# A change to a kernel

A Trainium2 kernel in raw Bass. Each change is traced through the code before it is run; then its result is given, and at the end why.

## The inputs

From the reference program:

~~~python
D_MODEL = 1024
BATCH = 1
SEQ = 256
DEPTH = 2
A_HEADS = 4
A_KEY_DIM = 128
A_VAL_DIM = 128
A_KEY_WIDTH = A_HEADS * A_KEY_DIM
A_WIDTH = A_HEADS * A_VAL_DIM
HGRN_CHUNK = 64
B_WIDTH = D_MODEL - A_WIDTH
B_BLOCKS = 8
B_BLOCK_DIM = B_WIDTH // B_BLOCKS
B_CONV = 4
RG_C = 8.0
C_HEADS = 16
C_HEAD_DIM = D_MODEL // C_HEADS
Q_BLOCK = 128
D_FF = 2816
FFN_CONV = 3
EPS = 1e-6
N_EVEN = (DEPTH + 1) // 2
N_ODD = DEPTH // 2
EVEN_SIZES = (A_KEY_WIDTH, A_KEY_WIDTH, A_WIDTH, A_WIDTH, B_WIDTH, B_WIDTH)
EVEN_IN = sum(EVEN_SIZES)
ODD_SIZES = (D_MODEL, D_MODEL, D_MODEL, C_HEADS)
ODD_IN = sum(ODD_SIZES)
N_MIXERS = 2
N_EVEN_2 = (DEPTH + 1) // 2
N_ODD_2 = DEPTH // 2
MLA_HEADS = 16
QK_NOPE = 64
QK_ROPE = 32
V_DIM = 64
Q_LORA = 384
KV_LORA = 256
MLA_IN = Q_LORA + KV_LORA + QK_ROPE
ROPE_THETA = 10000.0
NEG_INF = -1e30
S5_GROUP = 16
S5_GROUPS = D_MODEL // S5_GROUP
S5_STATE = 64
DT_MIN = 0.001
DT_MAX = 0.1
N_EXPERTS = 8
TOP_K = 2
D_FF_EXPERT = 3584
def setup_inputs(seed=0):
    out = dict(first_inputs(seed))
    for name, value in second_inputs(seed + 1).items():
        if name != "x":
            out[name + "_2"] = value
    return out
def setup_inputs(seed=0):
    import zlib
    import numpy as np
    out = dict(_drawn_inputs(seed))
    spreads = {}
    factors = {'hgrn_lb_logits': 4.924,
     'rg_ba': 8.0,
     'rg_bx': 8.0,
     'ffn_conv_b': 3.364,
     'mix_norm_2': 2.893,
     'mla_q_norm_2': 8.0,
     'mla_kv_norm_2': 5.224,
     's5_lambda_re_2': 64.0,
     's5_lambda_im_2': 26.824,
     's5_log_dt_2': 39.2,
     's5_b_re_2': 59.384,
     's5_b_im_2': 50.248,
     's5_c_re_2': 29.936,
     's5_c_im_2': 51.24,
     'ffn_norm_2': 3.825}
    for name, (base, spread) in spreads.items():
        noise = np.random.default_rng([zlib.crc32(name.encode()), seed]).standard_normal(out[name].shape)
        drawn = base * np.exp(spread * noise) if base else spread * noise
        out[name] = __import__('jax').numpy.asarray(drawn.astype(out[name].dtype))
    for name, factor in factors.items():
        out[name] = (out[name] * factor).astype(out[name].dtype)
    return out
~~~

## The kernel

This version passes the check below. Parts that the changes do not touch are left out, as marked.

~~~python
from contextlib import ExitStack
import numpy as np
import concourse.bass as bass
from concourse import mybir
P = 128
T = 256
D = 1024
KD = D // P
HEADS = 16
HD = D // HEADS
ROPE = 32
EPS = 1e-6
# ... lines 13 to 20 left out
EXPERTS = 8
# ... lines 22 to 31 left out
RING = 7
TURNS = FE_TILES // RING
ROUNDS = EXPERTS * TURNS
WEIGHTED_AT = 16
RETURN_AT = 16
ZEROED = 16 * (EXPERTS + 3)
CAP = 88
# ... lines 39 to 45 left out
TURN_B = float(np.float32(np.floor((2 * np.pi - TURN_A) * 2.0**21) / 2.0**21))
TURN_C = float(np.float32(2 * np.pi - TURN_A - TURN_B))
INV_TURN = float(np.float32(1 / (2 * np.pi)))
# ... lines 49 to 80 left out
FFN = {"ffn0": FF_TILES, "ffn1": FF_TILES, "ffn2": FF_TILES, "moe": EXPERTS * FE_TILES}
# ... lines 82 to 131 left out
def build_program(nc, a):
    ctx = ExitStack()
    with ctx:
# ... lines 135 to 152 left out
        wr = sb("wr", [P, KD, EXPERTS])
# ... lines 154 to 157 left out
        tiny = sb("tiny", [P, 24, 8])
        idx = sb("idx", [P, 2, 8], mybir.dt.uint32)
        col = sb("col", [P, 32])
        crowded = sb("crowded", [P, 1], mybir.dt.int32)
        pos_i = sb("pos_i", [1, T], mybir.dt.int32)
        rows_in = nc.dram_tensor("rows_in", (EXPERTS * T, D), F32, kind="Internal").ap()
        rows_out = nc.dram_tensor("rows_out", ((EXPERTS + 2) * CAP, D), F32, kind="Internal").ap()
# ... lines 165 to 169 left out
        before = cst[:, CST["before"]:CST["before"] + P]
# ... lines 171 to 195 left out
        def y_sum(d):
            return ps[:, d // 5, d % 5 * CAP:d % 5 * CAP + CAP]
        def pair(f, k):
            return ps[:, 4 + f % 2 * 2 + k, 0:T]
        def gate_up(f, k):
            if f % RING == RING - 1:
                return ps[:, 6, k * CAP:(k + 1) * CAP]
            return ps[:, 4 + f % RING % 2, k * CAP:(k + 1) * CAP]
# ... lines 204 to 250 left out
        moe_loaded = [sem(f"moe_loaded{i}") for i in range(RING)]
        moe_free = sem("moe_free")
        mo = {n: sem("mo_" + n) for n in (
            "sel", "pos", "posm", "flag", "hturned", "htaken", "pick", "gathered", "xready", "place",
# ... lines 255 to 312 left out
        xg = part(12, 3)[:, 0:KD * CAP].rearrange("p (a n) -> p a n", a=KD)
        first_picks = [part(i)[:, 0:2 * CAP].rearrange("p (g n) -> p g n", g=2) for i in (22, 23)]
        ye = part(18, 4)[0:CAP]
        weighted = part(17)[:, 0:2 * CAP].rearrange("p (g n) -> p g n", g=2)
        place = part(23)[0:CAP]
        ysum = part(26, 3)[:, 0:KD * CAP].rearrange("p (a n) -> p a n", a=KD)
# ... lines 319 to 322 left out
        k0T = part(37).rearrange("p (q n) -> p q n", q=KD)
        abar = mixT[:].rearrange("p a n -> p (a n)").rearrange("p (r t c) -> p r t c", r=2, t=S5_TILES)
        aT = proj[:, 8:16].rearrange("p a n -> p (a n)").rearrange("p (r q n) -> p r q n", r=2, q=KD)
        caT = part(12, 8).rearrange("p (r q n) -> p r q n", r=2, q=KD)
        xin = yT[:].rearrange("p a n -> p (a n)").rearrange("p (g d) -> p g d", g=2)
        spare = [part(20, 4), part(28, 4)]
        bexp = mixT[:].rearrange("p a n -> p (a n)").rearrange("p (r t c) -> p r t c", r=2, t=S5_TILES)
        bbar = proj[:, 8:16].rearrange("p a n -> p (a n)").rearrange("p (r t c) -> p r t c", r=2,
                                                                   t=S5_TILES)
        bT = vtok[:].rearrange("p r (q n) -> p r q n", n=P)
        cT = yT[:].rearrange("p a n -> p (a n)").rearrange("p (r q n) -> p r q n", r=2, q=KD)
        DT, LA, ANG, TRN, RED, MAG, SIN, ABS, COS, AR, AI, DEN, GR, GI, PHI, S1, AFULL, MAG2, PHI2 = range(19)
        (LMAX, LD0, LD1, LD2, LSUM, LREC, LB, OML, SPA, SPE, SPL, SPM, SP4, SP8, LG0, LG1, MX0, MX1,
         IX0, IX1, CB0, CB1, GA, GB) = range(24)
        scale_of = {"fox": 1.0, "mla": float(np.float32((HD + ROPE) ** -0.5))}
        at0 = {"fox": 0, "mla": HEADS}
        mix_at = {"fox": KD, "mla": 2 * KD}
        mix0 = {"even_out": 0, "odd_out": KD, "mla_o": 2 * KD}
        tile_slots = [(len(LOADED) - SLOTS + h // 2) % SLOTS for h in range(RING)]
        places = [slots[s][:, h % 2 * (UP + DOWN):(h % 2 + 1) * (UP + DOWN)]
                  for h, s in enumerate(tile_slots)]
        ups, downs = [x[:, 0:UP] for x in places], [x[:, UP:UP + DOWN] for x in places]
        hrow = proj[:, 8:16].rearrange("p a n -> p (a n)").rearrange("p (g d) -> p g d", g=2)
        xl = proj[0:CAP, 16:20].rearrange("p a n -> p (a n)")
        returned = [yT[:, 4:8].rearrange("p a n -> p (a n)"),
                    xbp[:].rearrange("p a n -> p (a n)")[:, 0:D],
                    rgw[:].rearrange("p k j n -> p (k j n)"), part(34, 4)]
        where = part(25)[:, 16:64].rearrange("p (n c) -> p n c", c=8)
        slot_row, back_row = idx[:, 0, 0:4], idx[:, 0, 4:8]
        no_rows = mixT[0:CAP, 0:4].rearrange("p a n -> p (a n)")
        block = ctx.enter_context(nc.Block())
        @block.sync
        def _(sp):
            for g in range(2):
                sp.dma_start(xin[:, g], a["x"][g]).then_inc(x_loaded[g], 16)
            sp.dma_start(cst[:, :], a["cst"]).then_inc(small_loaded, 16)
            sp.dma_start(vec[:, :], a["vec"]).then_inc(small_loaded, 16)
            first = UNIT_TILES // 2 * KD * P
            sp.wait_ge(slot_free, 1)
            sp.dma_start(slots[0][:, 0:first], a["w_even_in"][0, :, 0:first]).then_inc(first_loaded, 16)
            sp.dma_start(slots[0][:, first:], a["w_even_in"][0, :, first:]).then_inc(slot_loaded[0], 16)
            for name in STREAM:
                sizes, u0, w = phase_units(name), UNIT0[name], a["w_" + name]
                def load(u, unit, name=name, sizes=sizes, w=w, u0=u0):
                    sp.wait_ge(slot_free, unit + u0 + 1)
                    sp.dma_start(slots[(u0 + u) % SLOTS][:, 0:sizes[u]],
                                 w[bass.ds(unit, 1), :, 0:sizes[u]].rearrange("o p n -> p (o n)")
                                 ).then_inc(slot_loaded[(u0 + u) % SLOTS], 16)
                fours = len(sizes) // SLOTS if name in FFN and name != "ffn2" else 0
                if fours:
                    with sp.Fori(0, fours) as i:
                        for u in range(SLOTS):
                            load(u, i * SLOTS + u)
                for u in range(fours * SLOTS, len(sizes)):
                    if name == "even_in" and u == 0:
                        continue
                    load(u, u)
                    if name == "ffn2" and u == SLOTS - 1:
                        sp.wait_ge(x_ready, 6 * KD)
                        sp.dma_start(cT, a["s5_cT"]).then_inc(s5_loaded, 16)
                        sp.dma_start(bexp, a["s5_b"]).then_inc(s5_loaded, 16)
                    if name == "even_in" and u == 1:
                        for dst, small in ((rgw[:, :, :, :], "rgw"), (wf[:, :, :], "wf"),
                                           (wr[:, :, :], "wr"), (pos_i[:, :], "positions")):
                            sp.dma_start(dst, a[small]).then_inc(late_loaded, 16)
            def left(s):
                return SLOTS + max(n for n in range(len(LOADED)) if n % SLOTS == s) + 1
            def load_tile(h, unit):
                sp.dma_start(places[h], a["w_moe"][bass.ds(unit, 1), :, :].rearrange(
                                 "o p n -> p (o n)")).then_inc(moe_loaded[h], 16)
            for h in range(RING):
                sp.wait_ge(slot_free, left(tile_slots[h]))
                load_tile(h, h)
            with sp.Fori(1, ROUNDS) as i:
                for h in range(RING):
                    sp.wait_ge(moe_free, i * RING + h + 1)
                    load_tile(h, i * RING + h)
            sp.wait_ge(moe_free, ROUNDS * RING + 1)
            sp.dma_start(places[0][0:1, 0:P], a["w_moe"][0, 0:1, 0:P]).then_inc(moe_loaded[0], 16)
            for g in range(2):
                sp.wait_ge(out_taken, 2 * (g + 1))
                sp.dma_start(a["out"][g], proj[:, 0:8].rearrange("p a n -> p (a n)")[
                    :, g * D:(g + 1) * D]).then_inc(out_stored, 16)
            sp.wait_ge(out_stored, 32)
        @block.gpsimd
        def _(pool):
            pool.memset(ones[:, :], 1.0).then_inc(cleared, 1)
            pool.memset(xbp[:, :, 0:3], 0.0).then_inc(cleared, 1)
            pool.memset(no_rows, 0.0).then_inc(cleared, 1)
            pool.wait_ge(late_loaded, 16 * 4)
            pool.wait_ge(cleared, 3)
            for e in range(EXPERTS):
                pool.dma_start(rows_in[e * T:e * T + CAP, :], no_rows).then_inc(mo["scattered"], 16)
            for e in range(EXPERTS - 1, EXPERTS + 2):
                pool.dma_start(rows_out[e * CAP:(e + 1) * CAP, :], no_rows
                               ).then_inc(mo["scattered"], 16)
            pool.wait_ge(hg["scopied"], 2)
            pool.affine_select(out=sc, in_=sc, pattern=[[0, 16], [1, CHUNK]], base=0,
                               channel_multiplier=-1, compare_op=ALU.is_ge, fill=0.0
                               ).then_inc(hg["masked"], 1)
            pool.wait_ge(mix_ready, KD)
            for b in (0, 2):
                pool.tensor_copy(mask3[:, b * P:(b + 1) * P], mask).then_inc(at["maskmade"], 1)
            pool.memset(mask3[:, P:2 * P], 0.0).then_inc(at["maskmade"], 1)
            def load(e):
                if e > 2:
                    pool.wait_ge(mo["loaded"], 16 * (e - 2))
                n = CAP if e < EXPERTS else 1
                at_ = min(e, EXPERTS - 1) * T
                pool.dma_start(xl[0:n], rows_in[at_:at_ + n, :]).then_inc(mo["loaded"], 16)
            pool.wait_ge(mo["scattered"], ZEROED)
            pool.wait_ge(mo["rows"], 3)
            for n in range(4):
                pool.indirect_dma_start(
                    out=rows_in, out_offset=bass.IndirectOffsetOnAxis(ap=slot_row[:, n:n + 1], axis=0),
                    in_=hrow[:, n // 2], in_offset=None).then_inc(mo["scattered"], 16)
            pool.wait_ge(mo["scattered"], ZEROED + 16 * 4)
            load(2)
            for e in range(EXPERTS - 1):
                if e + 3 <= EXPERTS + 1:
                    pool.wait_ge(mo["gathered"], 2 * (e + 3))
                    load(e + 3)
                pool.wait_ge(mo["yeready"], 2 * e + 2)
                pool.dma_start(rows_out[e * CAP:(e + 1) * CAP, :], ye).then_inc(mo["ystored"], 16)
            pool.wait_ge(mo["ystored"], 16 * (EXPERTS - 1))
            for n in range(4):
                pool.indirect_dma_start(
                    out=returned[n], out_offset=None, in_=rows_out,
                    in_offset=bass.IndirectOffsetOnAxis(ap=back_row[:, n:n + 1], axis=0)
                    ).then_inc(mo["returned"], 16)
            pool.wait_ge(mo["returned"], 16 * 4)
        @block.scalar
        def _(act):
            own = Order(act, act_own)
            def squares(name, src, ready, first, at_=0):
                for c in range(dict(NORMS)[name]):
                    act.wait_ge(ready, first + c + 1)
                    act.activation(sq[:, at_ + c], src[:, c], ACT.Square).then_inc(sq_ready, 1)
            def root(name):
                n = NORM_NO[name]
                act.wait_ge(sum_ready, n + 1)
                if n:
                    act.wait_ge(rstd_ready, n)
                act.activation(rms[:, :], sum_of(name), ACT.Sqrt, bias=EPS,
                               scale=1.0 / (P * dict(NORMS)[name])).then_inc(rms_ready, 1)
            def pre_norm(name):
                squares(name, xT, x_ready, (X_VERSION[name] - 1) * KD)
                root(name)
            def late_norm(name, gain, i0, table=None):
                for c in range(KD):
                    act.wait_ge(x_ready, (X_VERSION[name] - 1) * KD + c + 1)
                    act.activation(hT[:, c], xT[:, c], ACT.Copy, scale=v(gain, i0 + c)
                                   ).then_inc(h_ready, 1)
                    act.activation(sq[:, c], xT[:, c], ACT.Square).then_inc(sq_ready, 1)
                root(name)
                if table:
                    act.activation(stat[:, 0, 0:1], ones[:, 0:1], table)
            def take(phase, i, dst, func=ACT.Copy, **kw):
                n = TILE0[phase] + i
                act.wait_ge(tile_ready, n + 1)
                src = (ps[:, 2 + n % 2, 0:T] if phase == "s5_in" else
                       glu_tile(i) if phase == "s5_glu" else
                       even_tile(i) if phase == "even_in" else work(n))
                act.activation(dst, src, func, **kw).then_inc(tile_taken, 1)
            def post_linear_norm(phase, name):
                for i in range(KD + 1):
# ... lines 489 to 685 left out
            def s5_parameters(k):
# ... lines 687 to 694 left out
                act.activation(s5p[:, COS], s5p[:, ABS], ACT.Sin, scale=-1.0,
                               bias=float(np.pi / 2)).then_inc(s5["trig"], 1)
            def mla():
# ... lines 698 to 705 left out
                act.activation(cos, mag_, ACT.Sin, scale=-1.0, bias=float(np.pi / 2)
# ... lines 707 to 722 left out
            def s5_mixer():
# ... lines 724 to 731 left out
                def sincos(q):
# ... lines 733 to 737 left out
                    act.activation(scs[q % 2], scs[q % 2], ACT.Sin, scale=-TWO_PI_SAFE,
                                   bias=float(np.pi / 2)).then_inc(s5["sincos"], 1)
# ... lines 740 to 792 left out
            def experts_gathered():
                with act.Fori(0, ROUNDS) as i:
                    for j in range(RING):
                        n = i * RING + (FT0["moe"] + j)
                        act.wait_ge(up_ready, 2 * n + 2)
                        act.activation(gbuf[j % 4][:, 0:CAP], gate_up(j, 0), ACT.Silu
                                       ).then_inc(gate_act, 1)
            def experts():
                act.wait_ge(mo["flag"], 1)
                with act.If(act.value_load(crowded[0:1, 0:1], min_val=0, max_val=1) == 1):
# ... lines 803 to 813 left out
                with act.Else():
                    experts_gathered()
                    act.activation(stat[:, 0, 0:1], ones[:, 0:1], ACT.Sqrt)
                    act.wait_ge(moe_free, RING + EXPERTS * FE_TILES)
                    act.activation(ysum[:, 5:8], ps[:, 1, 0:3 * CAP].rearrange("p (a n) -> p a n", a=3),
                                   ACT.Copy).then_inc(mo["yetaken"], 1)
                    act.wait_ge(mo["yturned"], 2 * EXPERTS)
                    act.wait_ge(mo["ystored"], 16 * (EXPERTS - 1))
                    act.activation(ye[:, 512:1024], ps[0:CAP, 7, :], ACT.Copy
# ... lines 823 to 887 left out
        def _(pe):
# ... lines 889 to 922 left out
            def linear(phase, src, ready, first, some=None, ring=WORK, bank0=4):
                tiles, k = LINEAR[phase]
                per = UNIT_TILES if k == KD else tiles
                for i in some or range(tiles):
# ... lines 927 to 938 left out
                    if i % per == per - 1 or i == tiles - 1:
                        pe.wait_ge(tile_ready, n + 1)
                        pe.sem_inc(slot_free, 1)
# ... lines 942 to 952 left out
            def feed_forward(phase):
# ... lines 954 to 1002 left out
                pe.sem_inc(slot_free, 1)
            def dense_seven(phase):
# ... lines 1005 to 1073 left out
                pe.sem_inc(slot_free, 1)
            def hgrn_rglru():
                tiles = LINEAR["even_in"][0]
                def project(i):
# ... lines 1078 to 1091 left out
                    if i % UNIT_TILES == UNIT_TILES - 1 or i == tiles - 1:
                        pe.wait_ge(tile_ready, i + 1)
                        pe.sem_inc(slot_free, 1)
# ... lines 1095 to 1241 left out
            def values(phase, src, k, n0):
                units = len(phase_units(phase))
                for half in range(2):
# ... lines 1245 to 1253 left out
                    if units == 2 or half == 1:
                        pe.wait_ge(at["vtile"], n0 + 2 * half + 2)
                        pe.sem_inc(slot_free, 1)
# ... lines 1257 to 1317 left out
            def s5_mixer():
# ... lines 1319 to 1352 left out
                def glu(i, chunks):
# ... lines 1354 to 1365 left out
                    if chunks[-1] == KD - 1:
                        m.then_inc(tile_ready, 1)
                        if i % UNIT_TILES == UNIT_TILES - 1 or i == 2 * KD - 1:
                            pe.wait_ge(tile_ready, n + 1)
                            pe.sem_inc(slot_free, 1)
                pe.wait_ge(s5["bbar"], 2)
                for n in range(16):
                    r, q = divmod(n, 8)
                    m = pe.transpose(ps[:, 4 + n // 4, (n % 4) * P:(n % 4 + 1) * P],
                                     bbar[:, r, 4 * q:4 * q + 4, :].rearrange("p t c -> p (t c)"),
                                     ident)
                    if n % 4 == 3:
                        m.then_inc(s5["bturned"], 1)
                pe.wait_ge(s5_loaded, 32)
                for r in range(2):
                    for q in range(KD):
                        for j in range(4):
                            k = 32 * j
                            m = pe.matmul(ps[k:k + 32, 1, r * T + q * 32:r * T + q * 32 + 32],
                                          bbar[:, r, 4 * q + j, :], cT[:, r, q, k:k + 32],
                                          start=r == q == 0, stop=True, skip_group_check=True)
                m.then_inc(s5["kernel"], 1)
                pe.wait_ge(s5["astep"], 2)
                for n in range(16):
                    r, q = divmod(n, 8)
                    if n % 4 == 0:
                        pe.wait_ge(s5["btaken"], n // 4 + 1)
                    m = pe.transpose(ps[:, 4 + n // 4, (n % 4) * P:(n % 4 + 1) * P],
                                     abar[:, r, 4 * q:4 * q + 4, :].rearrange("p t c -> p (t c)"),
                                     ident)
                    if n % 4 == 3:
                        m.then_inc(s5["bturned"], 1)
                projected((0,))
                pe.wait_ge(s5["btaken"], 8)
                pe.wait_ge(s5["cstep"], 2)
                inputs(0)
                pe.wait_ge(s5["kernel"], 2)
                for q in range(KD):
                    if q + 1 < KD:
                        projected((q + 1,))
                        inputs(q + 1)
                    if q == KD - 1:
                        glu(0, range(KD - 1))
                        glu(1, range(KD - 1))
                    outputs(q)
                glu(2, range(KD - 1))
                for i in range(3):
                    glu(i, (KD - 1,))
                for i in range(3, 2 * KD):
                    glu(i, range(KD))
                    if i % 2:
                        if i == 3:
                            pe.wait_ge(tile_taken, TILE0["s5_glu"] + 1)
                        turn_tokens(i // 2 - 1)
                turn_tokens(KD - 1)
            def turn_tokens(c):
                pe.wait_ge(x_ready, (X_VERSION["m3"] - 1) * KD + c + 1)
                if c == 4:
                    pe.wait_ge(mo["htaken"], 2)
                for g in range(2):
                    m = pe.transpose(turned_chunk(g, c), xT[:, c, g * P:(g + 1) * P], ident)
                if c % 4 == 3:
                    m.then_inc(mo["hturned"], 1)
                for g in range(2):
                    m = pe.matmul(ps[:, 2, g * 8:g * 8 + 8], xT[:, c, g * P:(g + 1) * P], wr[:, c, :],
                                  start=c == g == 0, stop=c == KD - 1, skip_group_check=True)
                if c == KD - 1:
                    m.then_inc(rt["logits"], 1)
            def router():
                pe.wait_ge(tile_taken, TILE0["s5_glu"] + 2 * KD)
                busy(4, 5)
                pe.wait_ge(mo["sel"], 2)
                both = sel[:].rearrange("p g n -> p (g n)")
                pe.matmul(ps[:, 3, 0:16], before, both, start=True, stop=False,
                          skip_group_check=True)
                for k in (8, 16):
                    pe.matmul(ps[:, 3, k:k + 8], ones[:, :], sel[:, 0], start=False, stop=k == 8,
                              skip_group_check=True)
                pe.matmul(ps[:, 3, 16:24], ones[:, :], sel[:, 1], start=False, stop=True,
                          skip_group_check=True).then_inc(mo["pos"], 1)
                for c in range(KD):
                    m = pe.matmul(ps[:, 6 + c // 4, c % 4 * P:c % 4 * P + P],
                                  v("final_norm", c).to_broadcast([P, P]), ident, start=True, stop=True,
                                  skip_group_check=True)
# ... lines 1450 to 1456 stand in the diff
                    for g in range(2):
                        m = pe.matmul(acc(e)[:, g * P:(g + 1) * P],
                                      tiny[:, CB0 + g, e:e + 1].to_broadcast([P, P]), ident,
                                      start=True, stop=True, skip_group_check=True)
                    if e % 2:
                        m.then_inc(rt["spread"], 1)
                pe.wait_ge(rt["taken"], 4)
                pe.wait_ge(rt["diag"], 2)
                for c in range(KD):
                    for g in range(2):
                        m = pe.matmul(ps[:, 4 + c // 2, c % 2 * T + g * P:c % 2 * T + (g + 1) * P],
                                      vtok[:, g, c * P:(c + 1) * P], mixd[g], start=True, stop=True,
                                      skip_group_check=True)
                    if c % 2:
                        m.then_inc(rt["hturned"], 1)
                pe.wait_ge(rt["taken"], 4 + KD)
                for b in range(4):
                    pe.matmul(ps[:, b, 0:1], ident, mask[:, 0:1], start=True, stop=False,
                              skip_group_check=True)
                with pe.Fori(0, EXPERTS) as e:
                    def up(f):
                        pe.wait_ge(moe_loaded[f % RING], e * (16 * TURNS) + 16 * (f // RING + 1))
                        for k in range(2):
                            for c in range(KD):
                                o = (k * KD + c) * P
                                m = pe.matmul(pair(f, k), ups[f % RING][:, o:o + P], hT[:, c],
                                              start=c == 0, stop=c == KD - 1, skip_group_check=True)
                            m.then_inc(up_ready, 1)
                    def down(f):
                        pe.wait_ge(hid_ready, e * FE_TILES + (FT0["moe"] + f + 1))
                        for d in range(KD):
                            m = pe.matmul(acc(d), downs[f % RING][:, d * P:(d + 1) * P], hid[f % 4],
                                          start=False, stop=False, skip_group_check=True)
                        m.then_inc(moe_free, 1)
                    up(0)
                    for f in range(FE_TILES):
                        if f + 1 < FE_TILES:
                            up(f + 1)
                        down(f)
                pe.wait_ge(moe_free, RING + EXPERTS * FE_TILES)
                pe.sem_inc(acc_ready, KD)
                pe.wait_ge(x_ready, X_VERSION["mf"] * KD)
                for c in range(KD):
                    for g in range(2):
                        m = pe.transpose(out_chunk(g, c), xT[:, c, g * P:(g + 1) * P], ident)
                    if c % 4 == 3:
                        m.then_inc(out_turned, 1)
            def experts_gathered():
                def gather(e):
                    pe.wait_ge(mo["pick"], 2 * e + 2)
                    for b in range(2):
                        for k in range(4):
                            c = 4 * b + k
                            for g in range(2):
                                for s in range(0, P, STRIP):
                                    m = pe.matmul(ps[s:s + STRIP, 2 * e + b, k * CAP:(k + 1) * CAP],
                                                  vtok[:, g, c * P + s:c * P + s + STRIP],
                                                  first_picks[e][:, g], start=g == 0, stop=g == 1,
                                                  skip_group_check=True)
                        m.then_inc(mo["gathered"], 1)
                def turn_rows(loads):
                    pe.wait_ge(mo["loaded"], loads)
                    for b in range(2):
                        for k in range(4):
                            for s in range(0, P, STRIP):
                                o = (4 * b + k) * P + s
                                m = pe.matmul(ps[s:s + STRIP, 2 + b, k * CAP:(k + 1) * CAP],
                                              xl[:, o:o + STRIP], ident[0:CAP, 0:CAP],
                                              start=True, stop=True, skip_group_check=True)
                        m.then_inc(mo["gathered"], 1)
                def turn_sums(copies):
                    pe.wait_ge(mo["yetaken"], copies)
                    for d in range(KD):
                        m = pe.transpose(ps[0:CAP, 6 + d // 4, d % 4 * P:d % 4 * P + P],
                                         ysum[:, d], ident)
                        if d % 4 == 3:
                            m.then_inc(mo["yturned"], 1)
                def turn_place():
                    pe.wait_ge(mo["weighted"], 2)
                    for g in range(2):
                        m = pe.transpose(ps[0:CAP, 2, g * P:(g + 1) * P], weighted[:, g], ident)
# ... lines 1538 to 1542 left out
                def up(j, loads, inputs=None):
                    pe.wait_ge(moe_loaded[j], loads)
# ... lines 1545 to 1554 left out
                def down(j, hids):
                    pe.wait_ge(hid_ready, hids)
                    for d in range(KD):
                        for s in range(0, P, STRIP):
                            o = d * P + s
                            m = pe.matmul(y_sum(d)[s:s + STRIP], downs[j][:, o:o + STRIP],
                                          hid[j % 4][:, 0:CAP], start=False, stop=False,
# ... lines 1562 to 1582 left out
                with pe.Fori(0, EXPERTS) as e:
# ... lines 1584 to 1591 left out
                pe.wait_ge(mo["yeready"], 2 * EXPERTS - 1)
# ... lines 1593 to 1595 left out
            def experts():
                pe.sem_inc(moe_free, RING)
# ... lines 1598 to 1600 left out
                with pe.If(pe.value_load(crowded[0:1, 0:1], min_val=0, max_val=1) == 0):
# ... lines 1602 to 1604 left out
            pe.sem_inc(slot_free, SLOTS)
# ... lines 1606 to 1641 left out
        def _(dve):
# ... lines 1643 to 1839 left out
            def feed_forward(phase, conv):
# ... lines 1841 to 1879 left out
                if phase == "moe":
                    with dve.Fori(0, EXPERTS) as e:
# ... lines 1882 to 2087 left out
            def s5_mixer():
# ... lines 2089 to 2110 left out
                    dve.wait_ge(s5["bu"], q + 1)
                    own.mark(dve.tensor_tensor(E, ur, sin_, ALU.mult))
                    own.mark(dve.tensor_tensor(B, ui, sin_, ALU.mult))
                    dve.wait_ge(s5["sincos"], 2 * q + 2)
                    own.mark(dve.tensor_tensor(C, ui, cos_, ALU.mult))
                    dve.tensor_tensor(A, ur, cos_, ALU.mult).then_inc(s5["rotated"], 1)
                    if q + 1 < KD:
                        if q:
                            dve.wait_ge(s5["state"], q)
                        turns(q + 1)
                    own.wait()
                    if q + 1 < KD:
                        phase(q + 1)
                    own.mark(dve.tensor_tensor(flat(C), flat(C), flat(E), ALU.subtract))
                    dve.wait_ge(s5["rotated"], q + 1)
                    own.mark(dve.tensor_tensor(flat(A), flat(A), flat(B), ALU.add))
                    own.wait()
                    for src, dst in ((A, B), (C, E)):
                        for j in range(4):
                            own.mark(dve.tensor_tensor_scan(
                                dst[:, j],
                                s5p[:, MAG2, 4 * q + j:4 * q + j + 1].to_broadcast([P, PAIRS]),
                                src[:, j], 0.0, ALU.mult, ALU.add))
                    if q:
                        skip(q - 1)
                    own.wait()
                    dve.tensor_tensor(flat(A), flat(B), flat(cos_), ALU.mult)
                    own.mark(dve.scalar_tensor_tensor(out=flat(C), in0=flat(E), scalar=-1.0,
                                                      in1=flat(sin_), op0=ALU.mult, op1=ALU.mult))
                    own.wait()
                    dve.scalar_tensor_tensor(out=flat(B), in0=flat(B), scalar=-1.0,
                                             in1=flat(sin_), op0=ALU.mult, op1=ALU.mult)
                    dve.scalar_tensor_tensor(out=flat(E), in0=flat(E), scalar=-1.0,
                                             in1=flat(cos_), op0=ALU.mult, op1=ALU.mult
                                             ).then_inc(s5["state"], 1)
                skip(KD - 1)
                dve.tensor_tensor(wr[:, :, :], wr[:, :, :], v("ffn_norm", 8, KD).rearrange(
                    "p (c o) -> p c o", o=1).to_broadcast([P, KD, EXPERTS]), ALU.mult
                    ).then_inc(rt["weights"], 1)
                dve.wait_ge(rt["weights"], 1)
                for c in range(KD):
                    dve.wait_ge(tile_taken, TILE0["s5_glu"] + 2 * c + 2)
                    step(dve.tensor_tensor(mixT[:, c], mixT[:, c], sq[:, c], ALU.mult))
                    dve.tensor_tensor(xT[:, c], xT[:, c], mixT[:, c], ALU.add).then_inc(x_ready, 1)
            def skip(q):
                dve.wait_ge(s5["y"], q + 1)
                dve.scalar_tensor_tensor(out=sq[:, q], in0=proj[:, q], scalar=v("s5_d", q),
                                         in1=ps[:, q % 2, 0:T], op0=ALU.mult, op1=ALU.add
                                         ).then_inc(s5["ysum"], 1)
            def router():
                dve.wait_ge(rt["logits"], 1)
                ix = tiny[:, IX0:IX0 + 2, :]
                lg = [col[:, 8 + 8 * g:16 + 8 * g] for g in range(2)]
                dve.tensor_copy(col[:, 8:24], ps[:, 2, 0:16]).then_inc(rt["sums"], 1)
                dve.wait_ge(rt["sums"], 1)
                for g in range(2):
                    own.mark(dve.max(tiny[:, MX0 + g, :], lg[g]))
                own.wait()
                for g in range(2):
                    own.mark(dve.max_index(idx[:, g, :], tiny[:, MX0 + g, :], lg[g]))
                own.wait()
                step(dve.tensor_copy(ix, idx[:, :, :]))
                for g in range(2):
                    own.mark(dve.tensor_scalar(tiny[:, LD0 + g, :], iota8, tiny[:, IX0 + g, 1:2], None,
                                               ALU.is_equal))
                own.wait()
                for g in range(2):
                    dve.scalar_tensor_tensor(out=sel[:, g], in0=iota8, scalar=tiny[:, IX0 + g, 0:1],
                                             in1=tiny[:, LD0 + g, :], op0=ALU.is_equal, op1=ALU.add
                                             ).then_inc(mo["sel"], 1)
                dve.wait_ge(rt["root"], 2)
                step(dve.reciprocal(col[:, 2:4], col[:, 0:2]))
                for g in range(2):
                    dve.tensor_scalar(tiny[:, GA, g:g + 1], tiny[:, MX0 + g, 1:2],
                                      tiny[:, MX0 + g, 0:1], col[:, 2 + g:3 + g], ALU.subtract,
                                      ALU.mult).then_inc(rt["diff"], 1)
                dve.wait_ge(mo["sel"], 2)
                dve.wait_ge(mo["pos"], 1)
                own.mark(dve.tensor_reduce(tiny[:, LMAX, 0:1], ps[:, 3, 16:24], AX.X, ALU.max))
                own.mark(dve.scalar_tensor_tensor(
# ... lines 2191 to 2197 stand in the diff
                picks(0)
                picks(1)
                dve.wait_ge(rt["exp"], 1)
                step(dve.tensor_scalar(tiny[:, GB, 0:2], tiny[:, GA, 0:2], 1.0, None, ALU.add))
                step(dve.reciprocal(tiny[:, GB, 0:2], tiny[:, GB, 0:2]))
                step(dve.tensor_tensor(tiny[:, GA, 0:2], tiny[:, GA, 0:2], tiny[:, GB, 0:2],
                                       ALU.mult))
                for g in range(2):
                    own.mark(dve.tensor_scalar(tiny[:, LG0 + g, :], iota8, tiny[:, IX0 + g, 0:1],
                                               tiny[:, GB, g:g + 1], ALU.is_equal, ALU.mult))
                    own.mark(dve.tensor_scalar(tiny[:, LD0 + g, :], iota8, tiny[:, IX0 + g, 1:2],
                                               tiny[:, GA, g:g + 1], ALU.is_equal, ALU.mult))
                own.wait()
                for g in range(2):
                    dve.tensor_tensor(tiny[:, CB0 + g, :], tiny[:, LG0 + g, :], tiny[:, LD0 + g, :],
                                      ALU.add).then_inc(rt["comb"], 1)
                dve.wait_ge(rt["comb"], 2)
                slot_rows()
            def slot_rows():
                for g in range(2):
                    for k in range(2):
                        own.mark(dve.scalar_tensor_tensor(
                            out=where[:, 2 * g + k, :], in0=iota8, scalar=tiny[:, IX0 + g, k:k + 1],
                            in1=posm[:, g], op0=ALU.is_equal, op1=ALU.mult))
                own.wait()
                step(dve.tensor_reduce(where[:, 4, 0:4], where[:, 0:4, :], AX.X, ALU.add))
                for at_, rows in ((0, T), (4, CAP)):
                    own.mark(dve.scalar_tensor_tensor(
                        out=where[:, 5, at_:at_ + 4].rearrange("p (g k) -> p g k", g=2),
                        in0=tiny[:, IX0:IX0 + 2, 0:2], scalar=float(rows),
                        in1=where[:, 4, 0:4].rearrange("p (g k) -> p g k", g=2),
                        op0=ALU.mult, op1=ALU.add))
                own.wait()
                dve.tensor_copy(idx[:, 0, :], where[:, 5, :]).then_inc(mo["rows"], 1)
            def picks(e):
                count = cst[:, CST["time"] + T // 2:CST["time"] + T // 2 + CAP]
                for g in range(2):
                    dve.tensor_scalar(first_picks[e][:, g], count, posm[:, g, e:e + 1], col[:, 2 + g:3 + g],
                                      ALU.is_equal, ALU.mult).then_inc(mo["pick"], 1)
            def final_norm():
                for g in range(2):
                    dve.wait_ge(fin["root"], g + 1)
                    step(dve.reciprocal(col[:, 6 + g:7 + g], col[:, 4 + g:5 + g]))
                    for half in range(2):
                        dve.scalar_tensor_tensor(
                            out=tokens(2 * g + half), in0=tokens(2 * g + half),
                            scalar=col[:, 6 + g:7 + g], in1=gain_row[:, half * 512:(half + 1) * 512],
                            op0=ALU.mult, op1=ALU.mult).then_inc(out_taken, 1)
            def experts_gathered():
                count = cst[:, CST["time"] + T // 2:CST["time"] + T // 2 + CAP]
                def take_input(e):
                    for b in range(2):
                        dve.wait_ge(mo["gathered"], 2 * e + b + 1)
                        dve.tensor_tensor(
                            xg[:, 4 * b:4 * b + 4],
                            ps[:, (2 if e else 0) + b, 0:4 * CAP].rearrange("p (c n) -> p c n", c=4),
                            v("ffn_norm", 8 + 4 * b, 4).rearrange("p (c o) -> p c o", o=1
                                                                  ).to_broadcast([P, 4, CAP]),
                            ALU.mult).then_inc(mo["xready"], 1)
                def weights(e):
                    for g in range(2):
                        dve.tensor_scalar(weighted[:, g], count, posm[:, g, e:e + 1],
                                          tiny[:, CB0 + g, e:e + 1], ALU.is_equal, ALU.mult
                                          ).then_inc(mo["weighted"], 1)
                def hidden(e, f):
                    n = e * FE_TILES + FT0["moe"] + f
                    dve.wait_ge(gate_act, n + 1)
                    dve.tensor_tensor(hid[f % RING % 4][:, 0:CAP], gbuf[f % RING % 4][:, 0:CAP],
                                      gate_up(f, 1), ALU.mult).then_inc(hid_ready, 1)
                def take_sums(e):
                    dve.wait_ge(moe_free, RING + (e + 1) * FE_TILES)
                    for d, n in ((0, 5), (5, 3))[0:1 if e == EXPERTS - 1 else 2]:
                        dve.tensor_copy(ysum[:, d:d + n], ps[:, d // 5, 0:n * CAP].rearrange(
                            "p (a n) -> p a n", a=n)).then_inc(mo["yetaken"], 1)
                def take_turned(e):
                    if e:
                        dve.wait_ge(mo["ystored"], 16 * e)
                    for b in range(1 if e == EXPERTS - 1 else 2):
                        dve.wait_ge(mo["yturned"], 2 * e + b + 1)
                        dve.tensor_copy(ye[:, b * 512:(b + 1) * 512],
                                        ps[0:CAP, 6 + b, :]
# ... lines 2279 to 2289 left out
                for e in range(EXPERTS):
                    for f in range(FE_TILES):
                        if f % RING == 0 and (f < FE_TILES - RING or e == EXPERTS - 1):
                            if f == 0:
                                dve.wait_ge(mo["xready"], 2 * TURNS * e + 2)
                            dve.sem_inc(mo["xready"], 2)
                        if f == FE_TILES - 1 and e < EXPERTS - 1:
# ... lines 2297 to 2305 left out
                        if e == EXPERTS - 2 and f == WEIGHTED_AT:
                            weights(e + 1)
                        if e == EXPERTS - 1 and RETURN_AT <= f < RETURN_AT + 4:
# ... lines 2309 to 2312 left out
                take_turned(EXPERTS - 1)
                dve.wait_ge(mo["pturned"], 1)
                dve.tensor_copy(place, ps[0:CAP, 2, 0:T]).then_inc(mo["place"], 1)
                for n in range(4):
                    add(n, 4 + n).then_inc(fin["tokens"], 1)
            def experts():
                with dve.If(dve.value_load(crowded[0:1, 0:1], min_val=0, max_val=1) == 1):
                    dve.sem_inc(mo["rows"], 2)
                    dve.sem_inc(mo["yeready"], 2 * EXPERTS)
                    dve.sem_inc(dve_own, 4)
# ... lines 2323 to 2345 left out
            own.mark(dve.tensor_tensor(tiny[:, LMAX, 0:4], v("lb_logits", 0, 4), v("lb_logits", 4, 4),
                                       ALU.max))
            own.wait()
            step(dve.tensor_tensor(tiny[:, LMAX, 0:4], tiny[:, LMAX, 0:4], v("lb_logits", 8, 4),
                                   ALU.max))
            for r in range(3):
                dve.tensor_tensor(tiny[:, LD0 + r, 0:4], v("lb_logits", 4 * r, 4),
                                  tiny[:, LMAX, 0:4], ALU.subtract).then_inc(lead_dve, 1)
# ... lines 2354 to 2415 left out
def layouts(i):
# ... lines 2417 to 2446 left out
    w = np.empty((EXPERTS, FE_TILES, P, 3, KD, P), np.float32)
    for k, name in enumerate(("moe_w_gate_2", "moe_w_up_2")):
        w[:, :, :, k] = i[name][0].reshape(EXPERTS, KD, P, FE_TILES, P).transpose(0, 3, 2, 1, 4)
    w[:, :, :, 2] = i["moe_w_down_2"][0].reshape(EXPERTS, FE_TILES, P, KD, P)
    f["w_moe"] = w.reshape(EXPERTS * FE_TILES, P, UP + DOWN)
    f["wr"] = i["moe_w_router_2"][0].reshape(KD, P, EXPERTS).transpose(1, 0, 2)
# ... lines 2453 to 2510 left out
~~~

## The check

Each version is built for the chip and then run in the instruction-level simulator with its race detector on. The run must end, and the outputs must be finite and agree with the reference within bounds. A version can fail by a data race, a semaphore race, a deadlock, NaN or inf, wrong values, a read of memory that it has not written, or a refusal by the build. The simulator fills memory that was never written with NaN and refuses most reads of bytes that still belong to an earlier tile.

## Change 1, to the kernel above

~~~diff
--- before.py
+++ after.py
@@ -1450,7 +1450,7 @@
                     if c % 4 == 3:
                         m.then_inc(fin["row"], 1)
             def experts_dense():
-                pe.sem_inc(mo["gathered"], 2 * EXPERTS)
+                pe.sem_inc(mo["gathered"], 2 * EXPERTS + 2)
                 pe.wait_ge(rt["comb"], 2)
                 pe.wait_ge(fin["rowtaken"], 2)
                 for e in range(EXPERTS):
@@ -2191,7 +2191,7 @@
                     out=posm[:].rearrange("p g n -> p (g n)"), in0=ps[:, 3, 0:16], scalar=1.0,
                     in1=sel[:].rearrange("p g n -> p (g n)"), op0=ALU.add, op1=ALU.mult))
                 own.wait()
-                dve.tensor_scalar(crowded[:, :], tiny[:, LMAX, 0:1], float(CAP), None, ALU.is_gt
+                dve.tensor_scalar(crowded[:, :], tiny[:, LMAX, 0:1], 10.0, None, ALU.is_gt
                                   ).then_inc(mo["flag"], 1)
                 dve.tensor_scalar(posm[:], posm[:], -1.0, None, ALU.add).then_inc(mo["posm"], 2)
                 dve.wait_ge(mo["posm"], 2)
~~~

### Trace

1. Hunk one, PE `experts_dense`: the bulk increment of `mo["gathered"]` goes from `2 * EXPERTS` = 16 to `2 * EXPERTS + 2` = 18. Hunk two, vector `router`: the threshold that produces `crowded` goes from `float(CAP)` = 88.0 to 10.0. The destination (`[P, 1]` int32), the source `tiny[:, LMAX, 0:1]` and the increment of `mo["flag"]` stay. No tile, bank or shape changes.

2. Which branch runs now? PSUM columns 16:24 of bank 3 hold tokens per expert, summed over both groups. Two choices for each of 256 tokens make 512 choices over 8 experts, so the largest count is at least 64, above 10. `crowded` is 1 for every input. PE skips the `== 0` branch, while act and dve enter their `== 1` branches. All three test the same word, so no engine takes the other side. The compare against 10.0 is an immediate of the same kind as 88.0 and is legal.

3. Does the pool, which has no branch, get through? Its loop waits `mo["gathered"], 2 * (e + 3)` for `e + 3 <= 9`. At e=0 it needs 6, at e=3 it needs 12, at e=5 it needs 16, and at e=6 it needs 18. The old bulk value 16 would stop at e=6 for ever. The new 18 satisfies it exactly.

4. The other pool waits in the dense case: `mo["rows"]` needs 3. `slot_rows` gives 1 and `dve.sem_inc(mo["rows"], 2)` gives 2, total 3. `mo["yeready"]` needs 2*6+2 = 14, and dve gives 16 at once. `mo["loaded"]`: load(3) needs 16 (load 2), load(9) needs 112, which is loads 2 to 8. `mo["ystored"]` needs 112, from seven stores issued at e=0..6. `mo["scattered"]` needs 16*11 = 176, from 8 + 3 zeroings, then 240 after four scatters. `mo["returned"]` reaches 64. No wait is left short.

5. Can bulk increments let transfers collide on `xl`? Each new load waits for the full count of the one before, and with only one newer load not yet issued, that count is exact. The Trainium skill's DMA page says that only the full increment of 16 proves that data landed; these waits use such totals. `xl` is not read by the printed dense code.

6. Indices: `slot_row` is expert*256 + position, below 2048. `back_row` is expert*88 + position. The gathered path is what passed, so counts are at most 88 on these inputs and the rows stay below 704. The rows for expert 7 were zeroed by the loop from `EXPERTS - 1`. Rows 0 to 615 get whatever `ye` holds; the returned data has no printed dense consumer.

7. Weight ring in the dense branch: PE adds RING=7 to `moe_free`, then one per `down`. For tile n, sync waits n+1, meaning n-6 downs, so tile n-7 is finished. At tile 7 this is one down; at tile 112 it is 106; at 223 it is 217. `up` waits `e * 64 + 16 * (f // 7 + 1)`: 16 at the first tile, 512 at e=7, f=27, and each ring slot receives 32 loads. The trailing transfer waits 225, which is 218 downs; the last use of `places[0]` is tile 217, already down. PE ends at 231 = 7 + 224.

8. PSUM: `pair(f, k)` uses banks 4 to 7 and the accumulators use banks 0 to 3. Four seed matmuls with `start=True` clear each bank's bits, so the first `down` overwrites all columns but column 0, where it adds to `mask[:, 0]`. The correctness of column 0 needs that column to be zero. The contents of `mask` are not printed, so this stays an open risk, not a finding.

9. Is unconditional pool traffic ordered with the dense branch's buffers? The stores read `ye` (parts 18 to 21), the scatters read `hrow`, and the returns write `yT[:, 4:8]`, `xbp`, `rgw` and part 34 onward. The dense bodies of act and dve are left out, so overlap cannot be shown or excluded. Printed PE lines use `vtok`, `mixd`, `hT`, `hid` and the weight places, none named as a pool destination.

10. Weighing: the threshold forces the dense computation, which covers all experts and should match the reference. The riskiest new dependency is the pool's wait for 18, closed by the new `pe.sem_inc(mo["gathered"], 2 * EXPERTS + 2)`. Remaining doubts are an unseen buffer overlap with pool transfers, then wrong values in column 0. The forecast is a pass, with a data race as the main alternative.

Verdict before the run: it passes the check (chance of passing: 66 in 100).

### Result

The version failed with a semaphore race.

~~~text
SemaphoreRace: The program ends on core 0 but no engine of the core is ordered after these semaphore increments. Wait for each on core 0 before the program ends (a plain Pool drain also waits for Pool's own DMAs):
  semaphore $223 moe_loaded0: SP (I-320) (incremented it to 528)
~~~

## Trying a fix

The message says that the program ends with no engine ordered after the increment of `moe_loaded0` to 528. `ROUNDS` is 32, so slot 0 gets 32 tile loads, 512 in all; the 33rd increment, to 528, belongs to SP's trailing transfer into `places[0][0:1, 0:P]`. The largest wait for slot 0 in the dense `up` is 7 * 64 + 16 * 4 = 512, and SP goes on to wait only for `out_taken` and `out_stored`. The threshold 10.0 sends PE into that branch; the gathered `up` likely waits for 528, hence the earlier pass. A repair can supply a wait for 16 * (ROUNDS + 1). SP is the place because it issues the transfer whichever branch runs. Slots 1 to 6 stop at 512, which the dense `up` awaits.

~~~diff
--- before.py
+++ after.py
@@ -400,4 +400,5 @@
             sp.wait_ge(moe_free, ROUNDS * RING + 1)
             sp.dma_start(places[0][0:1, 0:P], a["w_moe"][0, 0:1, 0:P]).then_inc(moe_loaded[0], 16)
+            sp.wait_ge(moe_loaded[0], 16 * (ROUNDS + 1))
             for g in range(2):
                 sp.wait_ge(out_taken, 2 * (g + 1))
~~~

The new wait counts all 33 transfers of slot 0, 528 in all, so SP is ordered after the last increment before it ends. It cannot block: the trailing transfer starts at `moe_free` 225, and the dense branch reaches 231. No later increment of this semaphore exists. The message lists no other semaphore, which favours a pass. What remains is a fault reported only afterwards, chiefly wrong values from the dense branch, whose act and dve bodies are not printed. Chance of passing: 83 in 100.

The patched version passed the check.

The run confirms the patch in the simulator, not run on a chip: the dense branch finishes with values inside the bounds. The wait cures the fault and keeps both lines of change 1. It gives up the possible overlap of the trailing transfer with SP's two output stores. A wait in PE's `experts_dense`, after its wait for `RING + EXPERTS * FE_TILES`, could serve instead. What the gathered `up` awaits stays a guess at left-out lines.

## Why change 1 failed

The rule comes from the message: some engine must be ordered after each transfer's semaphore increment before the program ends. SP's later output stores do not supply that order here. On a chip the tail transfer feeds no printed dense reader; the run does not show whether a late increment could disturb a following run.

The trace in hindsight. Step 7 went wrong by omission. It saw "The trailing transfer waits 225" and checked that tile 217 had left the buffer, which settles only whether the transfer may start. It did not ask who waits for its completion. Its figure "512 at e=7, f=27" is for `moe_loaded[6]`; slot 0 reaches the same value at f = 21, and one more `.then_inc(moe_loaded[0], 16)` follows. Step 10 carried the omission into its forecast: its remaining doubts name buffer overlap and column 0, not a completion that nobody awaits.

The counts in steps 3 and 4 hold, and the forced dense run got past the pool's wait for 18. Step 4 did not ask about the last `load(9)`, which brings `mo["loaded"]` to 128 with no wait for 128 printed on the dense path. The message notes that a plain Pool drain covers Pool's own DMAs and does not report it.

Steps 8 and 9 left column 0 and buffer overlap open. The patched version takes the dense branch and passes, so neither shows as a fault on these inputs; the left-out lines that decide them are still not printed.

To carry over. When a change sends a run down another branch, compare the final total of each semaphore that transfers raise with the highest wait that still runs, on any engine, in that branch or outside it; where the total is higher, find what orders an engine after the last increment. A transfer whose completion only the other branch awaits needs a wait on this path too, unless something else, such as a plain Pool drain, orders an engine after it.
